# A change to a kernel

A Trainium2 kernel in raw Bass. Each change is traced through the code before it is run; then its result is given, and at the end why.

## The inputs

From the reference program:

~~~python
D_MODEL = 1024
BATCH = 1
SEQ = 1024
DEPTH = 1
HEAD_DIM = 64
Q_BLOCK = 128
CONV_WIDTH = 3
CONV_CH = 256
DSA_HEADS = 4
IDX_HEADS = 4
IDX_DIM = 64
DSA_TOPK_MAX = 256
FOX_HEADS = 4
SWA_HEADS = 4
SWA_KV_HEADS = 2
WINDOW = 128
N_BRANCH = 4
BRANCH_WIDTH = 256
D_FF = -(-8 * D_MODEL // (3 * 256)) * 256
RMS_EPS = 1e-6
N_MOD = 6
IN_SIZES = (
    CONV_CH, CONV_CH, CONV_CH,
    DSA_HEADS * HEAD_DIM, HEAD_DIM, HEAD_DIM,
    IDX_HEADS * IDX_DIM, IDX_DIM, IDX_HEADS,
    FOX_HEADS * HEAD_DIM, FOX_HEADS * HEAD_DIM, FOX_HEADS * HEAD_DIM, FOX_HEADS,
    SWA_HEADS * HEAD_DIM, SWA_KV_HEADS * HEAD_DIM, SWA_KV_HEADS * HEAD_DIM,
    N_BRANCH * D_MODEL,
)
IN_WIDTH = sum(IN_SIZES)
kernel_name = "hybrid_gated_parallel_mixers"
_drawn_inputs = setup_inputs
def setup_inputs(seed: int = 0) -> dict:
    key = jax.random.key(seed)
    ks = jax.random.split(key, 16)
    nrm = lambda k, shape, s: jax.random.normal(k, shape, jnp.float32) * s
    return {
        "x": nrm(ks[0], (BATCH, SEQ, D_MODEL), 1.0),
        "c": nrm(ks[1], (BATCH, D_MODEL), 1.0),
        "w_ada": nrm(ks[2], (DEPTH, D_MODEL, N_MOD * D_MODEL), 0.5 * D_MODEL ** -0.5),
        "b_ada": nrm(ks[3], (DEPTH, N_MOD * D_MODEL), 0.02),
        "norm_g": 1.0 + nrm(ks[4], (DEPTH, 4, D_MODEL), 0.05),
        "w_in": nrm(ks[5], (DEPTH, D_MODEL, IN_WIDTH), D_MODEL ** -0.5),
        "conv_w": nrm(ks[6], (DEPTH, CONV_WIDTH, CONV_CH), CONV_WIDTH ** -0.5),
        "fox_bias": 2.0 + nrm(ks[7], (DEPTH, FOX_HEADS), 0.5),
        "swa_sinks": nrm(ks[8], (DEPTH, SWA_HEADS), 0.5),
        "w_branch": nrm(ks[9], (DEPTH, N_BRANCH, BRANCH_WIDTH, D_MODEL), BRANCH_WIDTH ** -0.5),
        "w_o": nrm(ks[10], (DEPTH, D_MODEL, D_MODEL), D_MODEL ** -0.5),
        "w_gate": nrm(ks[11], (DEPTH, D_MODEL, D_FF), D_MODEL ** -0.5),
        "w_up": nrm(ks[12], (DEPTH, D_MODEL, D_FF), D_MODEL ** -0.5),
        "w_down": nrm(ks[13], (DEPTH, D_FF, D_MODEL), D_FF ** -0.5),
    }
def setup_inputs(seed=0):
    import zlib
    import numpy as np
    out = dict(_drawn_inputs(seed))
    spreads = {}
    factors = {'fox_bias': 2.905, 'swa_sinks': 8.0}
    for name, (base, spread) in spreads.items():
        noise = np.random.default_rng([zlib.crc32(name.encode()), seed]).standard_normal(out[name].shape)
        drawn = base * np.exp(spread * noise) if base else spread * noise
        out[name] = __import__('jax').numpy.asarray(drawn.astype(out[name].dtype))
    for name, factor in factors.items():
        out[name] = (out[name] * factor).astype(out[name].dtype)
    return out
~~~

## The kernel

This version passes the check below. Parts that the changes do not touch are left out, as marked.

~~~python
from contextlib import ExitStack, contextmanager
import concourse.bass as bass
from concourse import mybir
F32 = mybir.dt.float32
F32R = mybir.dt.float32r
BF16 = mybir.dt.bfloat16
ALU = mybir.AluOpType
ACT = mybir.ActivationFunctionType
P = 128
D = 1024
L = 1024
KT = D // P
TT = L // P
HALF = 512
# ... lines 15 to 30 left out
T_IDX, T_CONV, T_FOX, T_SWA, T_AFS = 0, 3, 9, 13, 16
# ... lines 32 to 57 left out
class Order:
    def __init__(self, eng, sem):
        self.eng, self.sem, self.base, self.k = eng, sem, 0, 0
# ... lines 61 to 65 left out
    def then_wait(self, ins):
        self.mark(ins)
        self.wait()
# ... lines 69 to 76 left out
def build(nc, x, w_z, w_v, w_gates, w_o, w_ffn, w_ada, cols, rows, per_head, consts, window_bias, distance, out):
    with ExitStack() as ctx:
        def sb(name, shape, dt=F32):
            return ctx.enter_context(nc.sbuf_tensor(name, shape, dt))
        def sem(name):
            return ctx.enter_context(nc.semaphore(name))
# ... lines 83 to 102 left out
        silu_c = sb("silu_c", [P, KT])
        mod_col = sb("mod_col", [P, 4, KT])
        stat = sb("stat", [P, 3 * TT])
        root = sb("root", [P, 3 * TT])
        rstd = sb("rstd", [P, 3 * TT])
# ... lines 108 to 124 left out
        h_f = nc.alloc_sbuf_tensor_at("h_f", [P, 2, KT, L], F32, offset=h_t_at)
# ... lines 126 to 128 left out
        ps = ctx.enter_context(nc.psum_tensor("ps", [P, 8, HALF], F32))
# ... lines 130 to 156 left out
        x1 = region_b[:, :].rearrange("p (t n) -> p t n", t=8)
        ada_sum1 = region_c[:, :].rearrange("p (c n) -> p c n", c=2)
        forget = ada_sum1
# ... lines 160 to 163 left out
        g_row = [region_c[:, 0:L], region_c[:, L:2 * L]]
# ... lines 165 to 183 left out
                  T_FOX + 2: ("k", (ys[5], ys[7]), (stack_a[:, 2], stack_a[:, 2])),
                  T_FOX + 3: ("k", (ys[1], ys[2]), (ys[3], ys[3])),
                  T_DSA: ("q", (ys[4], ys[5]), (lo_c[0], lo_c[0])),
                  T_DSA + 1: ("q", (ys[6], ys[7]), (lo_c[0], lo_c[0]))}
        idx_keys = (ys[4], ys[4]), (ys[5], ys[5])
        dsa_keys = (stack_a[:, 1], stack_a[:, 1]), (stack_a[:, 2], stack_a[:, 2])
        fox_keys = [(stacks[T_FOX + 2 + i][1], (stacks[T_FOX + 2 + i][2][0], odd_lo[:, :])) for i in range(2)]
        stack_order = sorted(stacks)
        wo_at = [(ys[k], ys[k + 1]) for k in (4, 6, 0, 2)] + [(wide_a[:, 2 * k], wide_a[:, 2 * k + 1]) for k in range(4)]
        waste = w_t[:, :, :, D:GT]
        w_flat = w_t[:, :, :, :].rearrange("p a b n -> p (a b n)")
        slot_of = [w_flat[:, n * L:(n + 1) * L] for n in range(SLOTS - 1)] + [slot_c[:, :]]
        slot_hi, slot_lo = [s[:, 0:HALF] for s in slot_of], [s[:, HALF:L] for s in slot_of]
        slot_f = [w_f[:, n * L + HALF:(n + 1) * L] for n in range(SLOTS - 1)] + [region_c[:, HALF:L]]
        raw_at = [raw[:, 0, 0:D], raw[:, 1, 0:D], region_d[:, :]]
        def h_block(kh, half):
            at = (slice(None), slice(4 * kh, 4 * kh + 4), slice(half * HALF, (half + 1) * HALF))
            return (h_hi[at], h_lo[at]), (h_hi[at].bitcast(F32), h_lo[at].bitcast(F32))
        (b11, b11_f), (b12, b12_f), (b21, b21_f), (b22, b22_f) = (h_block(kh, half) for kh in (0, 1) for half in (0, 1))
        wide_f = region_b[:, :].rearrange("p (a c n) -> p a c n", a=4, c=4)
        t3, t2 = (wide_b[:, 0], wide_b[:, 1]), (wide_b[:, 2], wide_b[:, 3])
        t3_f, t2_f = (wide_f[:, 0], wide_f[:, 1]), (wide_f[:, 2], wide_f[:, 3])
        t1, t1_f = b12, tuple(h_f[:, a, 0:4, HALF:L] for a in range(2))
        t4, t4_f = (tuple(y[:, 1, a].rearrange("p b (c n) -> p (b c) n", c=2) for a in range(2)) for y in (y_t, y_f))
        step_moving = (b11, t2, b21, t3, t4, t1, b22)
        t_of, t_f_of = {1: t1, 2: t2, 3: t3, 4: t4}, {1: t1_f, 2: t2_f, 3: t3_f, 4: t4_f}
        def last_pair(t):
            return ps[:, 2 * (t % 4):2 * (t % 4) + 2, :].rearrange("p a n -> p (a n)")
        def down_order(q, last=False):
            return (q % 2, q // 2) if last else (q // 4 % 2, q // TT * 4 + q % 4)
        act_hi, act_lo = y_f[:, 0, 0], y_f[:, 0, 1]
        def quarter(a, f, half):
            return a[:, f, half * HALF:(half + 1) * HALF]
        LATE = ((0, 0), (1, 0), (1, 1), (0, 1))
        PAIR = ((0, 1), (2, 0))
        def operand(n):
            if n >= 14:
                return raw_at[1 + (n - 14) % 2][:, (n - 14) // 2 * HALF:(n - 14) // 2 * HALF + HALF]
            g, s = n // 7, n % 7
            a, b = PAIR[g]
            if s == 1:
                return slot_f[n % SLOTS]
            src = raw_at[b if s in (4, 5) else a]
            return src[:, HALF:L] if s in (2, 4, 6) else src[:, 0:HALF]
        def count(i, per, k, ahead=0):
            return i * per + (per * (ahead - 1) + k)
        def made(i, n, ahead=0):
            return count(i, OPERANDS, 4 + n + 1, ahead)
        rows_of = [slice(0, HD), slice(HD, P)]
        def again(n):
            return n % KT, slice(0, HALF) if n < KT else slice(HALF, UNSHIFTED * P)
        def lo_halves(T):
            return 2 * sum(t < T for t in stack_order)
        s_pack = sem("s_pack")
        s_rows = sem("s_rows")
        s_xt = [sem(f"s_xt{t}") for t in range(TT)]
        s_ada = [sem(f"s_ada{i}") for i in range(3)]
        s_ada_used = sem("s_ada_used")
        s_raw = [sem("s_raw0"), sem("s_raw1")]
        s_rawv = [sem(f"s_rawv{i}") for i in range(4)]
        s_scale_in = [sem(f"s_scale_in{k}") for k in range(KT)]
# ... lines 245 to 315 left out
        s_refill = [sem("s_refill_first"), sem("s_refill_rest")]
        s_mix_hi = sem("s_mix_hi")
        s_mix_lo = sem("s_mix_lo")
        s_oroot = sem("s_oroot")
        s_x1 = sem("s_x1")
        s_silu2 = sem("s_silu2")
        s_a = sem("s_a")
        s_a_hi = sem("s_a_hi")
        s_a_lo = sem("s_a_lo")
        s_x1_out = sem("s_x1_out")
        s_x1_in = [sem("s_x1_in0"), sem("s_x1_in1")]
        s_piece = [sem(f"s_piece{n}") for n in range(3)]
        s_slot_hi = sem("s_slot_hi")
        s_slot_lo = sem("s_slot_lo")
        s_combined = sem("s_combined")
        s_step = sem("s_step")
        s_first = sem("s_first")
        s_u = sem("s_u")
        s_silu3 = sem("s_silu3")
        s_act = sem("s_act")
        s_act_hi = sem("s_act_hi")
        s_act_lo = sem("s_act_lo")
        s_t_sum = sem("s_t_sum")
        s_t_hi = sem("s_t_hi")
        s_t_lo = sem("s_t_lo")
        t_place = {3: 1, 2: 2, 4: 3, 1: 4}
        s_y = sem("s_y")
        s_yf = sem("s_yf")
# ... lines 344 to 349 stand in the diff
        dve_order = sem("dve_order")
        act_order = sem("act_order")
        fox_units = [("fox", b, 2 * pair + j) for pair in range(2) for b in reversed(range(TT)) for j in range(2)]
        swa_units = [("swa", b, None) for b in range(TT)]
        dsa_units = [("dsa", b, h) for b in reversed(range(TT)) for h in range(HEADS)]
        units = fox_units + swa_units + dsa_units
        def group_of(u):
            kind, b, h = units[u]
            if kind == "fox":
                return O_FOX + h // 2 * TT + TT - 1 - b, h % 2 == 0, h % 2 == 1
            if kind == "swa":
                return O_SWA + b, True, True
            return O_DSA + 2 * (TT - 1 - b) + h // 2, h % 2 == 0, h % 2 == 1
        def split_group(u):
            g = group_of(u)[0]
            return g if g < O_SWA else g - TT
        def group_bank(u):
            return ps[:, 2 + group_of(u)[0] % 2, :]
        def group_values(u, y):
            kind, b, h = units[u]
            turned, over_den = (group_bank(u)[:, i * BW:(i + 1) * BW].rearrange("p (c n) -> p c n", c=BT)
                                for i in range(2))
            q = slice(b * P, (b + 1) * P)
            if kind == "swa":
                return y[:, :, q], turned, over_den
            return y[:, h // 2, q], turned[:, 0], over_den[:, 0]
        def window_cols(ap, b):
            v = ap.rearrange("p (h n) -> p h n", h=HEADS)
# ... lines 378 to 418 left out
        def score_units(n):
            every = [(b, h) for b in range(KB0, TT) for h in range(HEADS)]
            last = 2 * (T_FOX - T_CONV) - 5
            upto = [len(every) * max(m, 0) // last for m in range(last + 1)] + [len(every)] * 5
# ... lines 423 to 431 left out
        def _(sp):
# ... lines 433 to 435 left out
            def ada_load(n, chunk, k):
                if n >= 3:
                    sp.wait_ge(s_ada_used, 2 * KT + n - 2)
                src = w_ada[chunk, k] if k < KT else rows[chunk // 3:chunk // 3 + 1, :].partition_broadcast(P)
                sp.dma_start(ada_raw[n % 3], src).then_inc(s_ada[n % 3], 16)
            def tile_load(T, src, i=0, step=0):
                if T >= 2:
                    sp.wait_ge(s_w_lo, T - 1 + i * step)
                sp.dma_start(raw[:, T % 2, 0:src.shape[-1]], src).then_inc(s_raw[T % 2], 16)
# ... lines 445 to 447 left out
            for k in range(KT):
                sp.dma_start(h_f[:, 0, k], w_ada[1, k]).then_inc(s_scale_in[k], 16)
# ... lines 450 to 458 left out
            sp.wait_ge(s_ada_used, 2 * KT - 1)
# ... lines 460 to 503 left out
            for row in range(2):
                sp.dma_start(g_row[row], rows[2 + row:3 + row, :].partition_broadcast(P)).then_inc(s_rows, 16)
# ... lines 506 to 514 left out
            for t in range(TT):
                sp.dma_start(x1[:, t], x[t * P:(t + 1) * P, :]).then_inc(s_xt[t], 16)
            for j, m in enumerate(FFN_FIRST):
                if j == 4:
                    for t in range(TT):
                        sp.wait_ge(s_x1, t + 1)
                        sp.dma_start(x1_dram[:, t, :], x1[:, t]).then_inc(s_x1_out, 16)
# ... lines 522 to 530 left out
            def group_pieces(i, last):
# ... lines 532 to 536 left out
                if last:
# ... lines 538 to 546 left out
            for j, step in ((1, 9), (0, 11)):
                sp.wait_ge(s_step, count(FG - 1, STEPS, step))
                for t in range(4 * j, 4 * j + 4):
                    sp.dma_start(x1[:, t], x1_dram[:, t, :]).then_inc(s_x1_in[j], 16)
            for t in range(TT - 1):
                sp.wait_ge(s_final, t + 1)
                sp.dma_start(out[t * P:(t + 1) * P, :], x1[:, t]).then_inc(s_out, 16)
            for half in range(2):
                c = slice(half * HALF, (half + 1) * HALF)
                sp.wait_ge(s_final_last, half + 1)
                sp.dma_start(out[(TT - 1) * P:TT * P, c], x1[:, TT - 1, c]).then_inc(s_out, 16)
            sp.wait_ge(s_out, 16 * (TT + 1))
        @block.tensor
        def _(pe):
            def product(o, a_hi, a_lo, m_hi, m_lo, first, last, more=False):
                pe.matmul(o, a_hi, m_hi, start=first, stop=False, skip_group_check=more)
                pe.matmul(o, a_hi, m_lo, start=False, stop=False, skip_group_check=more)
                return pe.matmul(o, a_lo, m_hi, start=False, stop=last, skip_group_check=more)
            def tile_half(o, slot, half, k0=0, n=KT, m_hi=h_hi, m_lo=h_lo, read=None, between=None):
                for k in range(n):
                    w = slice((k0 + k) * P, (k0 + k + 1) * P)
                    c = slice(half * HALF, (half + 1) * HALF)
                    mm = product(o, w_t[:, slot, 0, w], w_t[:, slot, 1, w], m_hi[:, k, c], m_lo[:, k, c],
                                 k == 0, k == n - 1)
                    if read is not None:
                        mm.then_inc(read, 1)
                    if between is not None:
                        between(k)
                return mm
            def turn_x(t):
                pe.wait_ge(s_norm, t + 1)
                if t >= 2:
                    pe.wait_ge(s_hval, t - 1)
                    pe.wait_ge(s_hval_act, t - 1)
                for k in range(KT):
                    mm = pe.transpose(ps[:, 2 * (t % 2) + k // 4, (k % 4) * P:(k % 4 + 1) * P],
                                      xs[:, t, k * P:(k + 1) * P], ident)
                mm.then_inc(s_ht, 1)
            def norm_x1(t):
                pe.wait_ge(s_norm, TT + t + 1)
                for k in range(KT):
                    mm = pe.matmul(ps[:, NORM_BANK[t] + k // 4, (k % 4) * P:(k % 4 + 1) * P],
# ... lines 589 to 598 stand in the diff
                    pe.wait_ge(s_h, 2 * t + 1)
                if t >= 2:
                    pe.wait_ge(s_vn, t - 1)
                c = slice(t * P, (t + 1) * P)
                for k in range(KT):
                    if t and k == KT // 2:
                        pe.wait_ge(s_h, 2 * t + 2)
                    if t == 0 and k % 2 == 0:
                        pe.wait_ge(s_h if k % 4 else s_h0_lo, k // 4 + 1)
                        pe.wait_ge(s_vw_lo, k // 2 + 1)
                    mm = product(ps[:, 4 + t % 2, 0:VN], h_hi[:, k, c], h_lo[:, k, c], vw_hi[:, k, :],
                                 vw_lo[:, k, :], k == 0, k == KT - 1)
                mm.then_inc(s_v, 1)
            def keep_busy(n):
                for _ in range(n):
# ... lines 614 to 624 stand in the diff
            for t in range(TT):
                token_major(t)
                if t + 2 == UNSHIFTED:
                    pe.wait_ge(s_ada_used, 2 * KT)
                    pe.wait_ge(s_root, TT)
                    modulation(0, 6)
                if t + 2 < TT:
                    turn_x(t + 2)
            pe.wait_ge(s_shift_wide, 1)
            for k in range(KT):
                mm = pe.matmul(ps[:, 7, 0:VN], shift_wide[:, k], raw_v[:, k * VN:(k + 1) * VN], start=k == 0,
                               stop=k == KT - 1)
            mm.then_inc(s_value_row, 1)
            def z_half(T, half, bank=None):
                e = 2 * T + half
                if half == 0:
                    pe.wait_ge(s_w_lo, T + 1)
                if T == T_IDX:
                    pe.wait_ge(s_again, KT * (half + 1))
                if e >= 2:
                    pe.wait_ge(s_zf, e - 1)
                if T - 1 in stacks:
                    pe.wait_ge(s_z_lo, lo_halves(T - 1) + half + 1)
                tile_half(ps[:, half if bank is None else bank, :], T % 2, half).then_inc(s_z, 1)
            def z_group(T0, n):
                for T in range(T0, T0 + n):
                    z_half(T, 0)
                    z_half(T, 1)
# ... lines 653 to 701 left out
            def logits(u):
# ... lines 703 to 714 left out
                else:
# ... lines 716 to 722 left out
                    for c0 in range(0, (b + 1) * P, HALF):
# ... lines 724 to 726 left out
                        if here:
                            mm = pe.matmul(o[:, q], ident_b[:, :], tri_b[:, :], start=False, stop=True,
                                           skip_group_check=True)
# ... lines 730 to 747 left out
            def turn_out(u):
                g, _, last = group_of(u)
                if not last:
# ... lines 751 to 901 left out
            pe.wait_ge(s_ada_used, ADA_G1)
# ... lines 903 to 910 left out
            for k in range(KT):
# ... lines 912 to 925 left out
                if k == KT // 2:
                    pe.wait_ge(s_ada_used, ADA_ALL)
# ... lines 928 to 974 left out
            def first_down():
                for q in range(2 * TT):
# ... lines 977 to 982 left out
                    if q >= 4:
                        pe.wait_ge(s_yf, q - 3)
                    down_product(4 + q % 4, t, c)
            def step(i, g, s):
                n = 7 * g + s
                pe.wait_ge(s_slot_lo, made(i, n))
                if STEP_NEW[s] and s < 6:
                    pe.wait_ge(s_yf, count(i, 2 * TT, TT + 4 * g + STEP_BANK[s] + 1))
# ... lines 991 to 1005 left out
            def ffn_group(i, last):
# ... lines 1007 to 1009 left out
                for q in range(2 * TT):
                    c, t = down_order(q, last)
# ... lines 1012 to 1020 left out
                    if q >= TT and not last:
                        pe.wait_ge(s_yf, i * 16 + (q - 7))
                    if q >= TT and last and c == 0:
                        pe.wait_ge(s_y_norm, t - 3)
# ... lines 1025 to 1046 left out
        def _(act):
# ... lines 1048 to 1104 left out
            def square_sum(src, col, squares):
                order.then_wait(act.activation(squares, src, ACT.Square, accum_out=stat[:, col:col + 1]))
            def banks(b):
                return ps[:, b:b + 2, :].rearrange("p a n -> p (a n)")
            def roots(c0, c1, s):
                act.activation(root[:, c0:c1], stat[:, c0:c1], ACT.Sqrt, scale=1.0 / D,
                               bias=eps[:, 0:1]).then_inc(s, 1)
            act.wait_ge(s_pack, 48)
            act.activation(silu_c[:, :], c_col, ACT.Silu).then_inc(s_silu, 1)
# ... lines 1114 to 1117 left out
            def x_root(t):
                act.wait_ge(s_xt[t], 16)
                square_sum(xs[:, t], t, banks(6))
# ... lines 1121 to 1153 left out
            order.then_wait(act.activation(lf[:, 1, :], lf[:, 1, :], ACT.Exp, scale=-1.0))
# ... lines 1155 to 1165 left out
            def group_hi(u):
                g, _, last = group_of(u)
                if not last or units[u][0] == "swa":
# ... lines 1169 to 1289 left out
            def o_root(t):
                act.wait_ge(s_z, 2 * (T_WO + t + 1))
                square_sum(o_banks(t).rearrange("p a (b n) -> p a b n", b=2), TT + t, waste)
                roots(TT + t, TT + t + 1, s_oroot)
            def x1_root(t):
                act.wait_ge(s_x1, t + 1)
                square_sum(x1[:, t].rearrange("p (a b n) -> p a b n", a=2, b=2), 2 * TT + t, waste)
# ... lines 1297 to 1357 left out
            def ffn_group(i, last):
# ... lines 1359 to 1376 left out
                if not last:
# ... lines 1378 to 1380 left out
                if not last:
# ... lines 1382 to 1398 left out
                act.wait_ge(s_z, 2 * T_FFN + 6)
                if n == 17:
                    act.wait_ge(s_x1, TT)
                act.activation(slot_hi[n % SLOTS], raw[:, T % 2, c * HALF:(c + 1) * HALF], ACT.Copy) \
                   .then_inc(s_slot_hi, 1)
            def t_hi(T):
                act.wait_ge(s_t_sum, t_place[T])
                act.activation(t_of[T][0], t_f_of[T][1], ACT.Copy).then_inc(s_t_hi, 1)
            first_silu(0)
            first_a_hi(0)
            t_hi(3)
            first_silu(1)
            t_hi(2)
            first_a_hi(1)
            t_hi(4)
            first_silu(2)
            first_a_hi(2)
            for n in range(14, 18):
                first_down_split(n)
            first_silu(3)
            first_a_hi(3)
            slot_split(1, 0)
            slot_split(1, 1)
            t_hi(1)
            for n in range(2, SLOTS):
                slot_split(1, n)
            with act.Fori(1, FG - 1) as i:
                ffn_group(i, False)
            ffn_group(FG - 1, True)
            for t in range(TT):
                act.wait_ge(s_yf, 16 * (FG - 1) + 2 * (t + 1))
                square_sum(last_pair(t), t, h_f[:, 0, t % 2])
                roots(t, t + 1, s_yroot)
        @block.gpsimd
        def _(pool):
            order = Order(pool, pool_order)
            pool.memset(eps[:, :], EPS).then_inc(s_mix, 1)
            def split_lo(T, i=0, step=0, n=None):
                n = n or width(T)
                pool.wait_ge(s_w_hi, T + 1 + i * step)
                pool.tensor_tensor(w_t[:, T % 2, 1, 0:n], raw[:, T % 2, 0:n],
                                   w_t[:, T % 2, 0, 0:n].bitcast(F32), ALU.subtract).then_inc(s_w_lo, 1)
            def h_lo_part(v):
                pool.wait_ge(s_h_hi, v - 1)
                t, kh = (v // 2) % TT, v % 2
                at = (slice(None), slice(4 * kh, 4 * kh + 4), slice(t * P, (t + 1) * P))
                pool.tensor_tensor(h_lo[at], h_tmp[:, kh * HALF:(kh + 1) * HALF].rearrange("p (k n) -> p k n", k=4),
                                   h_hi[at].bitcast(F32), ALU.subtract).then_inc(s_h, 1)
            for piece in range(4):
                pool.wait_ge(s_h0_hi_act if piece >= 2 else s_h0_hi, piece % 2 + 1)
                at = (slice(None), slice(2 * piece, 2 * piece + 2), slice(0, P))
                pool.tensor_tensor(h_lo[at], h_tmp[:, 2 * piece * P:2 * (piece + 1) * P]
                                   .rearrange("p (k n) -> p k n", k=2), h_hi[at].bitcast(F32),
                                   ALU.subtract).then_inc(s_h if piece % 2 else s_h0_lo, 1)
            for t in range(1, TT):
                h_lo_part(2 * t)
                h_lo_part(2 * t + 1)
            split_lo(0)
            def stack_moves(T):
                kind, hi, lo = stacks[T]
                if kind == "k":
                    pool.wait_ge(s_zf, 2 * T + 2)
# ... lines 1461 to 1464 left out
                for dst, src, i in moves:
                    pool.dma_start(dst[rows_of[1 - i]], src[rows_of[i]]).then_inc(s_moved[T], 16)
# ... lines 1467 to 1485 left out
            def gate_tile(T, dt, first, i=0):
                for half in range(2):
# ... lines 1488 to 1490 left out
                    if first:
                        pool.tensor_tensor(mix, sig, prj, ALU.mult).then_inc(s_mix, 1)
                    else:
                        order.then_wait(pool.tensor_tensor(sig, sig, prj, ALU.mult))
                        pool.tensor_tensor(mix, mix, sig, ALU.add).then_inc(s_mix, 1)
# ... lines 1496 to 1582 left out
            def combine(i, g, k, ahead=0):
# ... lines 1584 to 1586 left out
                if k == 1:
                    pool.wait_ge(s_slot_lo, made(i, n0, ahead))
                    pool.wait_ge(s_piece[PAIR[g][1]], count(i, 32, 32 if g else 16, ahead))
                    ins = pool.tensor_tensor(a[:, low], a[:, low], b[:, low], ALU.subtract)
                elif k == 2:
                    slot_free(i, n0 + 1, ahead)
                    pool.wait_ge(s_combined, count(i, 10, 5 * g + 1, ahead))
                    ins = pool.tensor_tensor(slot_f[(n0 + 1) % SLOTS], b[:, high], a[:, low], ALU.subtract)
                elif k == 3:
                    pool.wait_ge(s_combined, count(i, 10, 5 * g + 1, ahead))
                    ins = pool.tensor_tensor(b[:, low], b[:, low], b[:, high], ALU.add)
                elif k == 4:
                    pool.wait_ge(s_slot_lo, made(i, n0 + 2, ahead))
                    ins = pool.tensor_tensor(a[:, high], a[:, high], b[:, high], ALU.subtract)
                else:
                    pool.wait_ge(s_combined, count(i, 10, 5 * g + 4, ahead))
                    ins = pool.tensor_tensor(a[:, high], a[:, high], a[:, low], ALU.add)
# ... lines 1604 to 1612 left out
            def ffn_group(i, last):
# ... lines 1614 to 1623 left out
                if not last:
# ... lines 1625 to 1637 left out
            first_a_lo(3)
            next_operands(1, 0)
            with pool.Fori(1, FG - 1) as i:
                ffn_group(i, False)
            ffn_group(FG - 1, True)
            for j in range(2):
                pool.wait_ge(s_x1_in[j], 64)
            for t in range(TT - 1):
                pool.wait_ge(s_y_norm, t + 1)
                pool.tensor_tensor(x1[:, t], x1[:, t], z[:, t], ALU.add).then_inc(s_final, 1)
        @block.vector
        def _(dve):
            order = Order(dve, dve_order)
            dve.wait_ge(s_pack, 48)
            dve.tensor_copy(ident_b[:, :], ident)
            order.mark(dve.tensor_copy(tri_b[:, :], tri))
            def weighted(dst, src, k):
                s = silu_c[:, k:k + 1] if k < KT else 1.0 / P
                if k == 0:
                    return dve.tensor_scalar(dst, src, s, None, ALU.mult)
                return dve.scalar_tensor_tensor(dst, src, s, dst, ALU.mult, ALU.add)
            def ada(late, k, dst):
                n = 2 * KT + late
                dve.wait_ge(s_ada[late % 3], 16 * (late // 3 + 1))
                if k:
                    dve.wait_ge(s_ada_used, n - (2 if n < ADA_G1 else 0))
                weighted(dst, ada_raw[late % 3], k).then_inc(s_ada_used, 1)
            def scale_sum(k):
# ... lines 1666 to 1672 stand in the diff
                    dve.wait_ge(s_ada_used, KT + k)
                weighted(ada_sum1[:, 0], shift_early[k], k).then_inc(s_ada_used, 1)
            def normed_x(t):
                dve.wait_ge(s_root, t + 1)
                order.then_wait(dve.reciprocal(rstd[:, t:t + 1], root[:, t:t + 1]))
# ... lines 1678 to 1684 stand in the diff
            normed_x(1)
            def vw_rest(i):
                part = vw_part[i]
                dve.wait_ge(s_vw_hi, i + 1)
                dve.tensor_tensor(vw_lo_flat[:, part], raw_v[:, part], vw_hi_flat[:, part].bitcast(F32),
                                  ALU.subtract).then_inc(s_vw_lo, 1)
            vw_rest(0)
            vw_rest(1)
            def mod_columns(at, i, g):
                dve.tensor_tensor(mod_col[:, i, :], at[:, 0:KT], bias_col[i], ALU.add)
                order.then_wait(dve.tensor_tensor(mod_col[:, i + 1, :], at[:, KT:2 * KT], bias_col[i + 1], ALU.add))
                return dve.scalar_tensor_tensor(mod_col[:, i + 1, :], mod_col[:, i + 1, :], 1.0, g, ALU.add, ALU.mult)
            dve.wait_ge(s_mod, 1)
            order.then_wait(dve.tensor_tensor(mod_col[:, 1, :], ps[:, 5, 0:KT], bias_col[1], ALU.add))
            dve.scalar_tensor_tensor(mod_col[:, 1, :], mod_col[:, 1, :], 1.0, g0_col, ALU.add, ALU.mult).then_inc(s_mod, 1)
            dve.wait_ge(s_mod, 2)
            def make_diag(t, col):
                if t >= 2:
                    dve.wait_ge(s_ht, TT + t - 1)
                dve.tensor_scalar(diag[:, t % 2, :], ident, rstd[:, col:col + 1], None, ALU.mult) \
                   .then_inc(s_norm, 1)
            def h_values(count, i):
                dve.wait_ge(s_ht, count + 1)
                if count:
                    dve.wait_ge(s_h, 2 * count - 1)
                bank = 2 * (count % 2) if count < TT else NORM_BANK[count - TT]
                for kk in range(KT // 2):
                    ins = dve.tensor_scalar(h_tmp[:, kk * P:(kk + 1) * P], ps[:, bank, kk * P:(kk + 1) * P],
                                            mod_col[:, i + 1, kk:kk + 1], mod_col[:, i, kk:kk + 1],
                                            ALU.mult, ALU.add)
                ins.then_inc(s_hval, 1)
            def first_h(piece):
                dve.wait_ge(s_ht, 1)
                for kk in range(2 * piece, 2 * piece + 2):
                    ins = dve.tensor_scalar(h_tmp[:, kk * P:(kk + 1) * P], ps[:, 0, kk * P:(kk + 1) * P],
                                            mod_col[:, 1, kk:kk + 1], mod_col[:, 0, kk:kk + 1], ALU.mult, ALU.add)
# ... lines 1721 to 1744 left out
            dve.tensor_tensor(mod_col[:, 0, :], ps[:, 6, 0:KT], bias_col[0], ALU.add).then_inc(s_mod, 1)
# ... lines 1746 to 1755 left out
            for n in range(2 * KT):
# ... lines 1757 to 1760 left out
                dve.scalar_tensor_tensor(h_again[n % 2][:, 0:c.stop - c.start], h_hi[:, k, c].bitcast(F32),
                                         mod_col[:, 0, k:k + 1], h_lo[:, k, c].bitcast(F32), ALU.add,
                                         ALU.add).then_inc(s_again_sum, 1)
            again_rest(2 * KT - 2)
            again_rest(2 * KT - 1)
            def stack_lo_half(T, half):
# ... lines 1767 to 1770 left out
                for j, (rows_, hi, lo) in enumerate(stack_parts(T)):
                    ins = dve.scalar_tensor_tensor(lo[rows_, c], ps[rows_, half, :], stack_scale(T, j),
                                                   hi[rows_, c].bitcast(F32), ALU.mult, ALU.subtract)
# ... lines 1774 to 1780 left out
            for t in range(UNSHIFTED):
                dve.tensor_tensor(vn[:, t], ps[:, 7, 0:VN], vn[:, t], ALU.add).then_inc(s_values, 1)
# ... lines 1783 to 1785 left out
            order.then_wait(dve.tensor_tensor(f3, vn[:, :, VFF:VFF + HEADS],
                                              fox_b.unsqueeze(1).broadcast_to((P, TT, HEADS)), ALU.add))
            dve.scalar_tensor_tensor(lf[:, 1, :], lf[:, 0, :], -1.0, lf[:, 0, :], ALU.mult, ALU.max) \
# ... lines 1789 to 1791 left out
            order.then_wait(dve.scalar_tensor_tensor(lf[:, 2, :], lf[:, 0, :], 0.0, lf[:, 1, :], ALU.min,
# ... lines 1793 to 1807 left out
            for b in range(KB0, TT):
                n = (b + 1) * P
                for h in range(HEADS):
                    dve.wait_ge(s_relu, r + 1)
                    w = vn[:, b, VWI + h:VWI + h + 1]
                    if h == 0:
                        ins = dve.tensor_scalar(sc_at[b], lg[r % 2][:, 0:n], w, None, ALU.mult)
                    else:
                        dve.wait_ge(s_score, r)
                        ins = dve.scalar_tensor_tensor(sc_at[b], lg[r % 2][:, 0:n], w, sc_at[b], ALU.mult, ALU.add)
# ... lines 1818 to 1820 left out
                order.mark(dve.tensor_tensor(sc_at[b][:, b * P:n], sc_at[b][:, b * P:n], tri, ALU.add))
# ... lines 1822 to 1824 left out
            for c in range(BT):
                dve.wait_ge(s_zf, 2 * (T_CONV + 2 * c + 2))
                dve.tensor_tensor(conv_z[:, 2:L + 2], z[:, 2 * c], z[:, 2 * c + 1], ALU.mult).then_inc(s_prod, 1)
                dve.wait_ge(s_prod, c + 1)
                order.wait()
                order.then_wait(dve.tensor_scalar(pt[c], conv_z[:, 0:L], conv_w[:, c, 0:1], None, ALU.mult))
                for k in (1, 2):
                    order.then_wait(dve.scalar_tensor_tensor(pt[c], conv_z[:, k:L + k], conv_w[:, c, k:k + 1],
                                                             pt[c], ALU.mult, ALU.add))
            for c in range(BT):
                dve.wait_ge(s_zf, 2 * (T_CONV + 5 + c))
                dve.tensor_tensor(pt[c], pt[c], z[:, 2 * c], ALU.mult).then_inc(s_conv, 1)
                if c == 0:
                    top_k([SIDE_BLOCK], 2)
            def forget_spread(h0):
                for j in range(2):
                    spread = lg[j].rearrange("p (t n) -> p t n", t=TT)
                    dve.tensor_tensor(spread, upper.unsqueeze(1).broadcast_to((P, TT, P)),
                                      fe[:, :, h0 + j:h0 + j + 1].broadcast_to((P, TT, P)), ALU.mult) \
                       .then_inc(s_fu, 1)
            def forget_sums(h0):
                for j in range(2):
                    dve.wait_ge(s_fp, h0 + j + 1)
                    for b in range(TT):
                        src = ps[:, 4 + 2 * j + b // 4, (b % 4) * P:(b % 4 + 1) * P]
                        dst = forget[:, j, b * P:(b + 1) * P]
                        if b == 0:
                            ins = dve.tensor_copy(dst, src)
                        else:
                            ins = dve.tensor_scalar(dst, src, forget[:, j, b * P - 1:b * P], None, ALU.add)
                        if b < TT - 1:
                            order.then_wait(ins)
                    ins.then_inc(s_forget, 1)
                dve.wait_ge(s_forget, h0 + 2)
            def dsa_bias(b):
                if b >= KB0:
                    order.mark(dve.tensor_tensor(sc_at[b], far[:, L - (b + 1) * P:L], sc_at[b], ALU.add))
            def group_over_den(u):
                kind, b, h = units[u]
                g, _, last = group_of(u)
                if not last:
# ... lines 1866 to 1869 left out
                if kind == "swa":
                    order.then_wait(dve.tensor_tensor(d, d, sink_e[:, u % 4, :], ALU.add))
                order.then_wait(dve.reciprocal(r, d))
# ... lines 1873 to 1876 left out
            def group_norm(u):
                kind, b, h = units[u]
                g, _, last = group_of(u)
                if not last:
# ... lines 1881 to 1885 left out
                order.then_wait(dve.tensor_copy(dst, turned))
                dve.tensor_tensor(dst, over_den, dst, ALU.mult).then_inc(s_y_raw, 1)
            def group_lo(u):
                kind, b, h = units[u]
                g, _, last = group_of(u)
                if not last or kind == "swa":
# ... lines 1892 to 1897 left out
            def biased(u):
# ... lines 1899 to 1905 left out
                if kind == "swa":
                    if u == U_SWA:
                        dve.wait_ge(s_table, 32)
                    for hh in range(HEADS):
                        ins = dve.tensor_tensor_reduce(
                            window_cols(lg[s], b)[:, hh], window_cols(o, b)[:, hh],
                            window_bias_cols(hh, b), 1.0, TAKEN, ALU.add, ALU.max,
# ... lines 1913 to 1915 left out
                    order.then_wait(dve.tensor_tensor(mx[:, s, :], mx[:, s, :], sinks, ALU.max))
                    order.then_wait(dve.tensor_scalar(neg[:, s, :], mx[:, s, :], -1.0, None, ALU.mult))
                    dve.tensor_tensor(sink_e[:, u % 4, :], sinks, neg[:, s, :], ALU.add).then_inc(s_neg, 1)
# ... lines 1919 to 1924 left out
                dve.tensor_tensor_reduce(lg[s][:, 0:w], o[:, 0:w], bias, -scale, -TAKEN, ALU.add, ALU.min,
# ... lines 1926 to 1972 left out
            for b in range(KB0, TT):
                order.mark(dve.tensor_scalar(sc_at[b], sc_at[b], TAKEN / 2, -BIG, ALU.is_gt, ALU.mult))
# ... lines 1975 to 1981 left out
            def g_rows(j):
                dve.wait_ge(s_row_sums, j + 1)
                sums = ps[:, 4 + 2 * j:6 + 2 * j, :].rearrange("p a n -> p (a n)")
                dve.tensor_tensor(g_row[j], sums, g_row[j], ALU.mult).then_inc(s_g_row, 1)
# ... lines 1986 to 1993 left out
            def residual(t):
# ... lines 1995 to 1997 left out
                order.then_wait(dve.reciprocal(rstd[:, c:c + 1], root[:, c:c + 1]))
                order.then_wait(dve.scalar_tensor_tensor(o, o, rstd[:, c:c + 1], g_row[0], ALU.mult, ALU.mult))
                dve.tensor_tensor(x1[:, t], o, x1[:, t], ALU.add).then_inc(s_x1, 1)
            def second_norm(t):
                dve.wait_ge(s_root, TT + t + 1)
                c = 2 * TT + t
                order.then_wait(dve.reciprocal(rstd[:, c:c + 1], root[:, c:c + 1]))
# ... lines 2005 to 2017 left out
            def first_product(n):
                dve.wait_ge(s_silu2, n + 1)
                dve.wait_ge(s_z, 2 * T_FFN + 2 * n + 2)
                dve.tensor_tensor(act2[n % 2], ps[:, 2 + n % 2, :], act2[n % 2], ALU.mult).then_inc(s_a, 1)
            def t_sum(T):
                o_hi, o_lo = t_f_of[T]
                if T == 3:
                    (p_hi, p_lo), (q_hi, q_lo) = b22_f, b12_f
                    order.mark(dve.tensor_tensor(o_lo, p_lo, q_lo, ALU.subtract))
                    order.then_wait(dve.tensor_tensor(o_hi, p_hi, q_hi, ALU.subtract))
                    other = o_hi
                elif T == 2:
                    dve.wait_ge(s_t_sum, t_place[3])
                    (p_hi, other), before = b11_f, t3_f[1]
                    order.then_wait(dve.tensor_tensor(o_lo, before, p_hi, ALU.add))
                else:
                    dve.wait_ge(s_t_sum, t_place[2])
                    (p_hi, other), before = b21_f, t2_f[1]
                    order.then_wait(dve.tensor_tensor(o_lo, p_hi, before, ALU.subtract))
                dve.tensor_tensor(o_lo, o_lo, other, ALU.add).then_inc(s_t_sum, 1)
# ... lines 2038 to 2043 left out
            def first_out(q):
                c, t = down_order(q)
                dve.wait_ge(s_y, q + 1)
                dve.tensor_copy(z[:, t, c * HALF:(c + 1) * HALF], ps[:, 4 + q % 4, :]).then_inc(s_yf, 1)
# ... lines 2048 to 2060 left out
            for q in range(2 * TT):
# ... lines 2062 to 2067 left out
                elif q == 5:
                    order.wait()
                    dve.tensor_tensor(o_lo, o_lo, o_hi, ALU.add).then_inc(s_t_sum, 1)
                elif q == 10:
                    t_rest(1)
            def y_norm(t):
                dve.wait_ge(s_yroot, t + 1)
                order.then_wait(dve.reciprocal(rstd[:, t:t + 1], root[:, t:t + 1]))
                dve.scalar_tensor_tensor(z[:, t], last_pair(t), rstd[:, t:t + 1], g_row[1], ALU.mult, ALU.mult) \
                   .then_inc(s_y_norm, 1)
            def sums(i, g, s):
# ... lines 2079 to 2084 left out
                def add(dst, src, bank):
                    dve.tensor_tensor(dst, ps[:, 4 * g + bank, :], src, ALU.add).then_inc(s_u, 1)
                ready(s)
                if s == 2:
                    dve.wait_ge(s_first, count(i, 2, g + 1))
                    add(upper, first, 1)
                elif s == 4:
                    add(both, first, 1)
                elif s == 5:
                    done(2)
                    add(other, both, 2)
                elif s == 6:
                    done(3)
                    add(both, both, 3)
                    done(1)
                    add(upper, upper, 3)
                else:
                    done(5)
                    add(upper, upper, 1)
            def product(i, v):
# ... lines 2105 to 2107 left out
                if v == 0:
                    dve.wait_ge(s_step, count(i, STEPS, 10))
                    src = ps[:, 4, :]
                else:
                    dve.wait_ge(s_u, count(i, 12, 6 + {1: 3, 2: 4, 3: 6}[v]))
                    src = at
                dve.tensor_tensor(at, src, quarter(act_hi, f, half), ALU.mult).then_inc(s_act, 1)
            def a_rest(i, v):
                dve.wait_ge(s_act_hi, count(i, 4, v + 1))
                dve.tensor_tensor(quarter(y_lo(0), *LATE[v]), quarter(act_lo, *LATE[v]),
                                  quarter(y_hi(0), *LATE[v]).bitcast(F32), ALU.subtract).then_inc(s_act_lo, 1)
            def ffn_group(i, last):
                for s in (2, 4, 5, 6, 7):
                    sums(i, 0, s)
                sums(i, 1, 2)
                product(i, 0)
                sums(i, 1, 4)
                a_rest(i, 0)
                sums(i, 1, 5)
                product(i, 1)
                a_rest(i, 1)
                sums(i, 1, 6)
                product(i, 2)
                a_rest(i, 2)
                sums(i, 1, 7)
                product(i, 3)
                a_rest(i, 3)
                for q in range(2 * TT):
                    c, t = down_order(q, last)
                    so_far = z[:, t, c * HALF:(c + 1) * HALF]
# ... lines 2138 to 2154 stand in the diff
    f = np.float32
    consts = np.stack([(i == j).astype(f), np.where(j <= i, 0, -BIG).astype(f), (i <= j).astype(f),
                       np.ones((P, P), f), -np.ones((P, P), f)], 1)
    j = np.arange(2 * P)[None, :]
    dist = i - j + P
    window = np.stack([np.where((dist >= 0) & (dist < WINDOW), -(2.0 ** -(h + 1)) * dist, -BIG)
                       for h in range(HEADS)], 1).astype(f).reshape(P, HEADS * 2 * P)
    distance = -(i + (L - P) - np.arange(L)[None, :]).astype(f)
    return consts, window, distance
def kernel(x, c, w_ada, b_ada, norm_g, w_in, conv_w, fox_bias, swa_sinks, w_branch, w_o, w_gate, w_up, w_down):
    import numpy as np
    import concourse.bacc as bacc
    from concourse.bass_utils import run_bass_kernel_spmd
    x, c, w_ada, b_ada, norm_g, w_in, conv_w, fox_bias, swa_sinks, w_branch, w_o, w_gate, w_up, w_down = (
        np.asarray(a) for a in (x, c, w_ada, b_ada, norm_g, w_in, conv_w, fox_bias, swa_sinks, w_branch, w_o,
                                w_gate, w_up, w_down))
    w_in, w_ada, b_ada, norm_g = w_in[0], w_ada[0], b_ada[0], norm_g[0]
    w_branch, w_o, w_gate, w_up, w_down = w_branch[0], w_o[0], w_gate[0], w_up[0], w_down[0]
    sizes = [256, 256, 256, 256, 64, 64, 256, 64, 4, 256, 256, 256, 4, 256, 128, 128, 4 * D]
    at = [sum(sizes[:i]) for i in range(len(sizes))]
    a_u, a_b, a_c, d_q, d_k, d_v, d_qi, d_ki, d_wi, f_q, f_k, f_v, f_f, s_q, s_k, s_v, g = at
    def span(a, n=P):
        return list(range(a, a + n))
    def tile(w, columns):
        return w[:, columns].reshape(-1, P, len(columns)).transpose(1, 0, 2).reshape(P, -1)
    z_cols = [span(d_qi), span(d_qi + P), span(d_ki, HD) + span(d_k, HD)]
    for ch in range(2):
        z_cols += [span(a_c + ch * P), span(a_u + ch * P)]
# ... lines 2183 to 2224 left out
~~~

## The check

Each version is built for the chip and then run in the instruction-level simulator with its race detector on. The run must end, and the outputs must be finite and agree with the reference within bounds. A version can fail by a data race, a semaphore race, a deadlock, NaN or inf, wrong values, a read of memory that it has not written, or a refusal by the build. The simulator fills memory that was never written with NaN and refuses most reads of bytes that still belong to an earlier tile.

## Change 1, to the kernel above

~~~diff
--- before.py
+++ after.py
@@ -344,6 +344,7 @@
         s_zero = sem("s_zero")
         s_yroot = sem("s_yroot")
         s_y_norm = sem("s_y_norm")
+        s_y_gain = sem("s_y_gain")
         s_final = sem("s_final")
         s_final_last = sem("s_final_last")
         s_out = sem("s_out")
@@ -589,10 +590,10 @@
                                    x1[:, t, k * P:(k + 1) * P], diag[:, t % 2, :], start=True, stop=True)
                 mm.then_inc(s_ht, 1)
             pe.wait_ge(s_pack, 48)
-            def modulation(c, bank):
+            def modulation(c, bank, begun=False):
                 for k in range(KT):
                     mm = pe.matmul(ps[:, bank, k:k + 1], ada_sum1[:, c, k * P:(k + 1) * P], ones[:, 0:1],
-                                   start=True, stop=True)
+                                   start=not begun, stop=True, skip_group_check=begun)
                 mm.then_inc(s_mod, 1)
             def token_major(t):
                 if t:
@@ -614,11 +615,15 @@
                     pe.matmul(ps[:, 4, 0:3 * P], ident, const[:, 2:5, :].rearrange("p a n -> p (a n)"), start=True,
                               stop=True)
             turn_x(0)
-            for k in range(3, KT):
-                pe.wait_ge(s_scale_in[k], 16)
-                keep_busy(2 if k < 5 else 1)
+            for k in range(2, KT - 2):
+                pe.wait_ge(s_ada_used, k)
+                keep_busy(2)
+            pe.wait_ge(s_scale_in[KT - 1], 16)
+            for k in range(KT):
+                pe.matmul(ps[:, 5, k:k + 1], h_f[:, 0, KT - 1, k * P:(k + 1) * P], silu_c[:, KT - 1:KT],
+                          start=k == 0, stop=False, skip_group_check=True)
             pe.wait_ge(s_ada_used, KT)
-            modulation(1, 5)
+            modulation(1, 5, True)
             turn_x(1)
             pe.wait_ge(s_mod, 2)
             keep_busy(3)
@@ -1666,7 +1671,7 @@
                 dve.wait_ge(s_scale_in[k], 16)
                 if k:
                     dve.wait_ge(s_ada_used, k)
-                weighted(ada_sum1[:, 1], h_f[:, 0, k], k).then_inc(s_ada_used, 1)
+                weighted(ada_sum1[:, 1], h_f[:, 0, k], k).then_inc(s_ada_used, 2 if k == KT - 2 else 1)
             def shift_sum(k):
                 dve.wait_ge(s_shift_in[k], 16)
                 if k:
@@ -1678,7 +1683,7 @@
                 dve.tensor_scalar(xs[:, t], xs[:, t], rstd[:, t:t + 1], None, ALU.mult).then_inc(s_norm, 1)
             dve.wait_ge(s_silu, 1)
             order.mark(dve.memset(mod_col[:, 0, :], 0.0))
-            for k in range(KT):
+            for k in range(KT - 1):
                 scale_sum(k)
                 if k == 2:
                     normed_x(0)
@@ -2138,17 +2143,22 @@
                     src = ps[:, q % 8, :]
                     dve.wait_ge(s_y, i * 16 + (q + 1))
                     dve.tensor_tensor(src if last else so_far, src, so_far, ALU.add).then_inc(s_yf, 1)
+                    if last and t == TT - 1:
+                        dve.wait_ge(s_yf, i * 16 + (q + 1))
+                        dve.tensor_tensor(so_far, src, g_row[1][:, c * HALF:(c + 1) * HALF], ALU.mult).then_inc(s_y_gain, 1)
                     if last and c and t >= 1:
                         y_norm(t - 1)
             with dve.Fori(1, FG - 1) as i:
                 ffn_group(i, False)
             ffn_group(FG - 1, True)
-            y_norm(TT - 1)
-            dve.wait_ge(s_y_norm, TT)
+            dve.wait_ge(s_yroot, TT)
+            order.then_wait(dve.reciprocal(rstd[:, TT - 1:TT], root[:, TT - 1:TT]))
+            dve.wait_ge(s_y_gain, 2)
             dve.wait_ge(s_x1_in[1], 64)
             for half in range(2):
                 c = slice(half * HALF, (half + 1) * HALF)
-                dve.tensor_tensor(x1[:, TT - 1, c], x1[:, TT - 1, c], z[:, TT - 1, c], ALU.add).then_inc(s_final_last, 1)
+                dve.scalar_tensor_tensor(x1[:, TT - 1, c], z[:, TT - 1, c], rstd[:, TT - 1:TT], x1[:, TT - 1, c],
+                                         ALU.mult, ALU.add).then_inc(s_final_last, 1)
 def _host():
     import numpy as np
     i, j = np.arange(P)[:, None], np.arange(P)[None, :]
~~~

### Trace

1. Hunks in order.
- Adds semaphore `s_y_gain`.
- `modulation` gains `begun`, which sets `start=not begun` and `skip_group_check=begun`.
- PE prologue: the keep-busy loop now waits on `s_ada_used` 2 to 5. Eight new matmuls go from `h_f[:, 0, 7]` and `silu_c[:, 7:8]` into bank 5, columns 0 to 7. Then comes `modulation(1, 5, True)`.
- `scale_sum(6)` increments `s_ada_used` by 2.
- The DVE loop stops at `KT - 1`, so `scale_sum(7)` is gone.
- Tail: for the last group at t = 7, a new multiply from PSUM by `g_row[1]` goes into `z`. `y_norm(7)` is replaced by a reciprocal and a fused multiply-add into `x1`.

2. `s_ada_used` arithmetic. `scale_sum(0)` leaves 1. `scale_sum(5)` waits 5 and leaves 6. `scale_sum(6)` waits 6 and leaves 8. `shift_sum(0)` does not wait. `shift_sum(1)` waits KT+1 = 9, and eight shift sums end at 16 as before. SP's `2 * KT - 1` = 15 is met by `shift_sum(6)`, also as before, and `ada`'s n = 16 base holds. The PE waits of 2, 3, 4, 5 and 8 are all reachable. Could an early `shift_sum(0)` increment satisfy the wait for 8? Added to 6 it gives only 7, so the wait still needs the step of 2. All printed increments come from the DVE.

3. Is an increment of 2 legal on a compute instruction? The Trainium skill's overview states that compute semaphores go by 1, against 16 for DMA. `then_inc(s, value)` takes a value, and the rule reads as a convention of counting. The page names no refusal, so this stays a small open risk of a build refusal.

4. Arithmetic of the modulation. The old sum was over k = 0..7 of `silu_c[:, k] * w_ada[1, k]` per partition, followed by a product with ones over partitions. Now the ones product covers k = 0..6, and the missing term is sum over p of `h_f[p, 0, 7, kP+m] * silu_c[p, 7]`. That is the new matmul: stationary [128,128], moving [128,1], output [128,1]. Both operands are F32, as with the old `ada_sum1` and `ones`. The total is equal.

5. Written bits in bank 5. The k = 0 matmul has `start=True`: it clears the bits of the whole bank on four quadrants and writes column 0. For k = 1..7 `start=False` meets clear bits and overwrites, setting one column each. `modulation(1, 5, True)` then has `start=False` on all eight, and every bit is set, so each accumulates. No matmul between them touches bank 5: keep-busy writes bank 4, `turn_x(0)` banks 0 and 1. The later `modulation(0, 6)` keeps `start=True`. The second product reads `ada_sum1[:, 1]` after the wait for KT, which is the completion of `scale_sum(6)`.

6. Who fills the new operands? `h_f[:, 0, 7]` comes from SP's load with `s_scale_in[7]`, and PE waits 16 on it. `silu_c` comes from ACT with `s_silu`. PE has no such wait, but it waits `s_ada_used` 5, and the DVE issued those sums after `dve.wait_ge(s_silu, 1)`. The order is transitive and closed.

7. Is `h_f[7]` overwritten before PE has read it? It aliases the `h_hi` area. DVE's first h values need `mod_col[:, 1]`, built after `dve.wait_ge(s_mod, 1)`. That increment sits on the last modulation matmul, behind the eight readers, and the tensor page says matmuls complete in program order. Writers of `h_hi` follow through `s_mod`. SP's loads after line 449 are partly left out, so nothing can be said of them. Bank 5 is written earlier than before, and the only printed ACT scratch is `banks(6)`, that is banks 6 and 7.

8. Tail trips. `down_order(q, True)` gives c = q % 2, t = q // 2. At q = 14: t = 7, c = 0, bank 6. The add writes bank 6 in place and raises `s_yf` to 16i+15. The new wait asks for exactly 16i+15, then z[:, 7, 0:512] = bank 6 times `g_row[1][:, 0:512]`. At q = 15 it is bank 7, value 16i+16, upper half. The wait closes both the read of the fresh sum and the overwrite of `so_far`, which the add read. One PSUM and one SBUF input are legal, and the output is F32 in SBUF. For `last=False` nothing is emitted.

9. Could the gain multiply meet ACT in a bank? At q = 14 ACT is at most on t = 6, banks 4 and 5. At q = 15, the increment to 16i+16 releases both the DVE multiply on bank 7 and ACT's `square_sum(last_pair(7), ...)` over banks 6 and 7. Nothing orders these two. Both only read: ACT's squares go to `h_f[:, 0, 1]`, the DVE result to `z`. No byte is written, so values cannot differ in memory order. But the PSUM page says that ScalarE and VectorE reads of one bank × quadrant at the same time raise `PSUM_COLLISION`, reads against reads included. On the chip this is a real hazard. ACT walks bank 6 first, for about 512/1.2 = 427 ns after its access latency, and DVE walks bank 7 for about 512/0.96 = 533 ns, so the windows can overlap. Whether the simulator's detector counts two reads is not shown by the printed lines. A detector of unordered accesses that needs a write would stay silent.

10. Removed `y_norm(7)`. `s_y_norm` now ends at 7. Pool waits at most TT-1 = 7, and PE's `t - 3` at most 4. `y_norm(6)` still runs at q = 15, c = 1. Its `s_yroot` wait of 7 needs `s_yf` 16i+14, already reached. ACT's eighth root needs 16i+16, reached before `y_norm(6)`. There is no cycle.

11. Final pair. `s_yroot` 8 precedes the reciprocal of column 7, and `order.then_wait` completes `rstd`. `s_y_gain` 2 covers both z halves. `s_x1_in[1]` 64 covers tiles 4 to 7. The fused op gives (z·rstd) + x1, with z = y·g, the same formula with a different rounding order. Output goes over its own input at identical positions. The two halves raise `s_final_last` to 1 and 2, as SP waits. Pool touches only t < 7.

12. Semaphore total grows by one; the printed part does not let it be formed.

13. Weighing. Counts, bits, values and waits all close. The riskiest new access is the multiply's read of bank 7 beside ACT's square of the same bank. No printed line orders the pair; the fact that both are reads keeps the bytes right. A bank-conflict report is the main way to fail, followed by the increment of 2. The forecast is a pass, with the bank conflict as the ranked alternative.

Verdict before the run: it passes the check (chance of passing: 64 in 100).

### Result

The version failed with a data race.

~~~text
PsumBankConflict: PSUM bank conflict (core 0): Activation READ(ps) and the earlier DVE READ(ps) both use PSUM bank 7, partitions 0-31, and nothing orders them: the earlier instruction is DVE instruction #1569 and engine Activation is only synchronized with DVE instructions through #1568.
Prior Instruction I-10637 : DVE TensorTensor wait:S[s_yf]>=176 out=[dt.float32@region_a_set+7680:[[8192, 128], [1, 512]]] in=[dt.float32@ps_set+3584:[[4096, 128], [1, 512]], dt.float32@region_c_set+1536:[[2048, 128], [1, 512]]] op=AluOpType.mult  update:S[s_y_gain]++1
Current Instruction I-7745 : ACT Activation wait:S[s_yf]>=176 out=[dt.float32@h_f_54_set+1024:[[16384, 128], [1, 1024]], dt.float32@stat_set+7:[[24, 128], [1, 1]]] in=[dt.float32@ps_set+3072:[[4096, 128], [1, 1024]], 0, 1, 0] func=ActivationFunctionType.Square  update:S[act_order]++1
~~~

## Trying a fix

Step 9 found it: on bank 7, ACT's Square and the gain multiply, DVE #1569, both wait only for `s_yf` 176. ACT is ordered only through #1568, the add. A repair must order ACT's last square after the multiply, whose `s_y_gain` reaches 2; this keeps the multiply before the root.

~~~diff
--- before.py
+++ after.py
@@ -1433,4 +1433,6 @@
             for t in range(TT):
                 act.wait_ge(s_yf, 16 * (FG - 1) + 2 * (t + 1))
+                if t == TT - 1:
+                    act.wait_ge(s_y_gain, 2)
                 square_sum(last_pair(t), t, h_f[:, 0, t % 2])
                 roots(t, t + 1, s_yroot)
~~~

The value 2 needs both multiplies, so ACT's square of banks 6 and 7 starts after each. No cycle arises: the multiply waits only for `s_yf`, and `y_norm(6)` behind it needs `s_yroot` 7, which ACT raises before the new wait. The DVE then touches banks 4 and 5 only. The semaphore count is unchanged. The remaining risk is a fault in the final pair that the conflict hid; the printed waits there close. Chance of passing: 92 in 100.

The patched version passed the check.

The pass confirms that the added wait removes the reported conflict and that no further fault stops the run; it was not run on a chip. The patch cures the fault: the order is real, and the multiply still comes before the root. It gives up the overlap of ACT's last square, its bank 6 part included, with the multiply on bank 7. The step of 2 and the modulation hunks were not tested alone. The "must" before the run is too strong: holding the multiply on bank 7 until ACT's last square has completed would also separate the two reads, but it would give up the multiply's place before the root.

## Why change 1 failed

The deciding rule is the Trainium skill's PSUM page: two engines may not access one bank × quadrant at the same time, reads against reads included. Before the change, `y_norm(TT - 1)` read the pair only behind its wait for `s_yroot` 8, which ACT raises after its last square has completed.

On a chip the run can go wrong if the windows overlap: the page reports `PSUM_COLLISION` (status 1004) and wrong data for colliding readers.

The trace in hindsight. Step 9 found the exact pair and wrote "Nothing orders these two", then let it go with "A detector of unordered accesses that needs a write would stay silent". That detector was assumed. The PSUM page includes two reads in its rule, so the unordered pair should have decided the forecast.

Step 9 is also false in "No byte is written, so values cannot differ in memory order": the page reports wrong data in colliding reads. Step 13 repeats it with "the fact that both are reads keeps the bytes right".

Step 10 took up the removal of `y_norm(7)` but checked only counts and that no cycle forms. It did not note that the `s_yroot` wait in `y_norm(7)` kept DVE's PSUM read behind ACT's; in the change that wait stands only after the multiply.

The build refusal that step 3 left open for the increment of 2 did not come: both versions were built and reached the simulator. That settles nothing about a chip.

To carry over. When a read of PSUM is moved ahead of a wait on another engine's reader, check that something still orders the two engines on every bank and quadrant that they share. Here one increment released both. Two unordered reads there are a conflict, not a harmless overlap.
